# A change to a kernel

A Trainium2 kernel in raw Bass. Each change is traced through the code before it is run; then its result is given, and at the end why.

## The inputs

From the reference program:

~~~python
D_MODEL = 1024
BATCH = 1
SEQ = 512
DEPTH = 2
HEAD_DIM_ATTN = 64
N_HEADS_SB = 8
N_HEADS_DIL = 8
WIDTH_SB = N_HEADS_SB * HEAD_DIM_ATTN
WIDTH_DIL = N_HEADS_DIL * HEAD_DIM_ATTN
ATTN_WIDTH = WIDTH_SB + WIDTH_DIL
DIL_CONFIGS = ((128, 1), (512, 4), (2048, 16))
Q_BLOCK = 128
NUM_BUCKETS = 32
MAX_DISTANCE = 2048
N_HEADS_MLSTM = 8
HEAD_DIM_MLSTM = D_MODEL // N_HEADS_MLSTM
MLSTM_WIDTH = N_HEADS_MLSTM * HEAD_DIM_MLSTM
MLSTM_CHUNK = 128
CONV_WIDTH = 4
FORGET_BIAS_LO = 3.0
FORGET_BIAS_HI = 6.0
D_FF = 2816
N_EVEN = (DEPTH + 1) // 2
N_ODD = DEPTH // 2
EPS = 1e-6
RMS_EPS = 1e-6
LN_EPS = 1e-5
MIX_WIDTH = D_MODEL
POOL_WIDTH = MIX_WIDTH // 2
POOL_WINDOWS = (2, 4, 8, 16)
POOL_GROUPS = len(POOL_WINDOWS)
POOL_GROUP_DIM = POOL_WIDTH // POOL_GROUPS
SSM_WIDTH = MIX_WIDTH - POOL_WIDTH
SSM_GROUP_DIM = 16
SSM_GROUPS = SSM_WIDTH // SSM_GROUP_DIM
SSM_STATE = 64
DT_MIN = 0.001
DT_MAX = 0.1
CONV_CHANNELS = D_MODEL
CONV_KERNEL = 31
N_EVEN_2 = (DEPTH + 1) // 2
def setup_inputs(seed=0):
    out = dict(first_inputs(seed))
    for name, value in second_inputs(seed + 1).items():
        if name != "x":
            out[name + "_2"] = value
    return out
def setup_inputs(seed=0):
    import zlib
    import numpy as np
    out = dict(_drawn_inputs(seed))
    spreads = {}
    factors = {'mlstm_head_g': 21.919,
     'even_norm_2': 3.741,
     'pool_scale_2': 7.115,
     'ssm_log_dt_2': 41.688,
     'ssm_a_re_2': 64.0,
     'ssm_a_im_2': 37.752,
     'ssm_b_re_2': 55.376,
     'ssm_b_im_2': 50.432,
     'ssm_c_re_2': 54.648,
     'ssm_c_im_2': 51.72,
     'odd_norm_2': 4.361,
     'conv_b_2': 22.722,
     'conv_ln_g_2': 18.569,
     'conv_ln_b_2': 51.012}
    for name, (base, spread) in spreads.items():
        noise = np.random.default_rng([zlib.crc32(name.encode()), seed]).standard_normal(out[name].shape)
        drawn = base * np.exp(spread * noise) if base else spread * noise
        out[name] = jnp.asarray(drawn.astype(out[name].dtype))
    for name, factor in factors.items():
        out[name] = (out[name] * factor).astype(out[name].dtype)
    return out
~~~

## The kernel

This version passes the check below. Parts that the changes do not touch are left out, as marked.

~~~python
from contextlib import ExitStack
import numpy as np
import concourse.bass as bass
from concourse import mybir
F32 = mybir.dt.float32
F32R = mybir.dt.float32r
ALU = mybir.AluOpType
ACT = mybir.ActivationFunctionType
AX = mybir.AxisListType
P = 128
T = 512
D = 1024
# ... lines 13 to 20 left out
HEADS = 8
# ... lines 22 to 30 left out
CH = 2 * 16
NCH = T // STEP
# ... lines 33 to 37 left out
PACKED = 1280
# ... lines 39 to 78 left out
VEC = {}
# ... lines 80 to 89 left out
C_ID, C_TRI, C_ONE, C_INV = 0, P, 2 * P, 3 * P
# ... lines 91 to 101 left out
def build(nc, x_in, weights, vecs, consts, rel_bias, buckets, w_gates, pool_w, bst, cst, scratch, turn, park, out):
    ctx = ExitStack()
    with ctx:
        def sem(name):
            return ctx.enter_context(nc.semaphore(name))
        def chunks(ap, n=None):
            return ap.rearrange("p (a n) -> p a n", n=n or T)
# ... lines 109 to 111 left out
        X, XH, XL, HF, MIX = 0, 4096, 8192, 12288, 16384
# ... lines 113 to 117 left out
        x = chunks(place("x", X, 4096)[:, :])
        xh = chunks(place("xh", XH, 4096, F32R)[:, :])
        xl = chunks(place("xl", XL, 4096, F32R)[:, :])
        xs = place("xs", XH, 8192)
        xh_f = xh.bitcast(F32)
        sq = chunks(xs[:, 0:4096])
        hf_f = place("hf", HF, 4096)
        hf = chunks(hf_f[:, :])
        mix = place("mix", MIX, 24576)
        hh = chunks(place("hh", MIX, KF * T, F32R)[:, :])
        hl = chunks(place("hl", MIX + KF * T, KF * T, F32R)[:, :])
        raw = chunks(place("raw", RAW, RING * SLOT)[:, :], SLOT)
        wh = chunks(place("wh", WH, RING * SLOT, F32R)[:, :], SLOT)
        wl = chunks(place("wl", RAW, RING * SLOT, F32R)[:, :], SLOT)
# ... lines 132 to 141 left out
        small = sb("small", 320)
# ... lines 143 to 149 left out
        ident = cst_sb[:, C_ID:C_ID + P]
        negtri = cst_sb[:, C_TRI:C_TRI + P]
# ... lines 152 to 161 left out
        x_sq, root, rate_post, rate_pre, both = (cols[:, 4 * j:4 * j + 4] for j in range(5))
        gauge = chunks(xs[:, :])
        gauge_mix = chunks(region0(0, 16 * T))
        gauge0 = chunks(region0(0, 8 * T))
        def region(start, n):
            return mix[:, start:start + n]
        qkT = chunks(region(0, 16 * T))
        va = chunks(region(8192, 4 * T))
        vd = chunks(region(10240, 4 * T))
        strip = chunks(region(12288, HEADS * T))
        mqk = chunks(region(0, 16 * T))
        mv = region(8192, 4 * D).rearrange("p (a n) -> p a n", n=D)
        sigo = chunks(region(12288, KD * T))
        uin = chunks(region(0, 8 * T))
        zin = chunks(region(4096, 8 * T))
        cos_f, sin_f, dec_f = (region(8192 + NSTATE_T * NCH * j, NSTATE_T * NCH) for j in range(3))
        ut_f = region(14336, NSTATE_T * NCH)
        lag_f = [region(16384 + 2048 * q, 2048) for q in range(2)]
        toep_f = region(20480, 2048)
        y_hi = chunks(place("y_hi", MIX + 10240, 4 * T, F32R)[:, :])
        y_lo = chunks(place("y_lo", MIX + 12288, 4 * T, F32R)[:, :])
        y_hi_f = y_hi.bitcast(F32)
        gpad = region(0, KD * (T + PAD)).rearrange("p (a n) -> p a n", n=T + PAD)
        cc = chunks(region(4608, KD * T))
        zz = chunks(region(8704, KD * T))
        banks = ctx.enter_context(nc.psum_tensor("banks", [P, 8, T], F32))
# ... lines 188 to 272 left out
        a_ex = sem("a_ex")
        a_exp = sem("a_exp")
        a_ln = sem("a_ln")
        a_mx = sem("a_mx")
        a_odl = sem("a_odl")
        a_oev = sem("a_oev")
        a_oev2 = sem("a_oev2")
        a_osb = sem("a_osb")
        a_p = sem("a_p")
        a_rc = sem("a_rc")
        a_rl = sem("a_rl")
        a_s = sem("a_s")
        a_sadd = sem("a_sadd")
        a_spr = sem("a_spr")
        a_t = sem("a_t")
        a_tc = sem("a_tc")
        a_w = sem("a_w")
        a_z = sem("a_z")
# ... lines 291 to 375 left out
        NMX, LSUM, RL = 288, 296, 304
        def col(c, n=16):
            return small[:, c:c + n]
        spare = 2 * KF * T
        bk = region(spare, STRIP_W)
        rb = region(spare + 640, 8)
        lines = region(spare + 648, STRIP_W)
# ... lines 383 to 392 left out
            act.activation(lines[0:HEADS, :].rearrange("p (a n) -> p a n", a=2),
                           banks[0:HEADS, 4:6, 0:320], ACT.Copy).then_inc(prep_act, 1)
            act.wait_ge(prep_act, 1)
            act.dma_start(bass.AP(tensor=scratch.tensor, offset=scratch.offset, ap=[[STRIP_W, HEADS], [1, STRIP_W]]),
                          lines[0:HEADS, :]).then_inc(line_out, 16)
        def strip_copies(act):
            act.wait_ge(line_out, 16)
            row = HEADS * STRIP_W
            act.dma_start(bass.AP(tensor=scratch.tensor, offset=scratch.offset + row, ap=[[row, P], [1, row]]),
                          bass.AP(tensor=scratch.tensor, offset=scratch.offset, ap=[[0, P], [1, row]])
                          ).then_inc(strip_out, 16)
        def rates_scalar(act):
            act.activation(col(DT), vec[:, VEC["log_dt"]:VEC["log_dt"] + 16], ACT.Exp).then_inc(prep_exp, 1)
            act.wait_ge(prep_x, 1)
            act.activation(col(E1), col(XR), ACT.Exp).then_inc(prep_exp, 1)
            act.activation(col(SI), col(PHI), ACT.Sin, scale=TWO_PI).then_inc(prep_exp, 1)
            act.activation(col(S2), col(PHI), ACT.Sin, scale=TWO_PI / 2).then_inc(prep_exp, 1)
        chain = [0]
        def link(dve, ins):
            chain[0] += 1
            ins.then_inc(prep, 1)
            dve.wait_ge(prep, chain[0])
        def prep_vector(dve):
            link(dve, dve.memset(rb[NB_BUCKETS:LB, :], 1.0))
            dve.memset(inv_d, 1.0 / D)
            dve.memset(eps[:, 0:1], EPS_RMS)
            dve.memset(eps[:, 1:2], EPS_LN)
            dve.memset(negones[:, :], -1.0).then_inc(tiles_freed, FREE0)
            dve.memset(unused(), 0.0).then_inc(h_lo, 2)
            dve.memset(unused(), 0.0).then_inc(h_mul, 2)
        def credits_vector(dve):
            dve.memset(unused(), 0.0).then_inc(conv_act, 2)
        def halve_vector(dve):
            for c in (8, 40, 56, 88):
                dve.tensor_scalar(vec[:, c:c + 8], vec[:, c:c + 8], 0.5, None, ALU.mult).then_inc(halved, 1)
        def rates_vector(dve):
            are, aim = (vec[:, VEC[n]:VEC[n] + 16] for n in ("a_re", "a_im"))
            tt = dve.tensor_tensor
            ts = dve.tensor_scalar
            dve.wait_ge(prep_exp, 1)
            link(dve, tt(col(XR), are, col(DT), ALU.mult))
            link(dve, tt(col(TA), aim, col(DT), ALU.mult))
            link(dve, ts(col(TA), col(TA), float(1 / (2 * np.pi)), None, ALU.mult))
            link(dve, ts(col(TB), col(TA), ROUND, ROUND, ALU.add, ALU.subtract))
            tt(col(PHI), col(TA), col(TB), ALU.subtract).then_inc(prep_x, 1)
            dve.wait_ge(prep_x, 1)
            link(dve, ts(col(TA), col(XR), 0.5, -0.5, ALU.min, ALU.max))
            link(dve, dve.memset(col(SER), 1.0))
            for k in range(9, 1, -1):
                link(dve, dve.scalar_tensor_tensor(col(SER), col(SER), 1.0 / k, col(TA), ALU.mult, ALU.mult))
                link(dve, ts(col(SER), col(SER), 1.0, None, ALU.add))
            link(dve, tt(col(SER), col(SER), col(TA), ALU.mult))
            link(dve, tt(col(MASK), col(TA), col(XR), ALU.is_equal))
            link(dve, tt(col(SER), col(SER), col(MASK), ALU.mult))
            link(dve, ts(col(MASK), col(MASK), -1.0, 1.0, ALU.mult, ALU.add))
            dve.wait_ge(prep_exp, 4)
            link(dve, ts(col(E1), col(E1), -1.0, None, ALU.add))
            link(dve, tt(col(E1), col(E1), col(MASK), ALU.mult))
            link(dve, tt(col(EM), col(E1), col(SER), ALU.add))
            link(dve, ts(col(R_), col(EM), 1.0, None, ALU.add))
            link(dve, tt(col(S2), col(S2), col(S2), ALU.mult))
            link(dve, ts(col(CO), col(S2), -2.0, 1.0, ALU.mult, ALU.add))
            link(dve, tt(col(NR), col(EM), col(CO), ALU.mult))
            link(dve, dve.scalar_tensor_tensor(col(NR), col(S2), -2.0, col(NR), ALU.mult, ALU.add))
            link(dve, tt(col(NI), col(R_), col(SI), ALU.mult))
            link(dve, tt(col(DEN), are, are, ALU.mult))
            link(dve, tt(col(TA), aim, aim, ALU.mult))
            link(dve, tt(col(DEN), col(DEN), col(TA), ALU.add))
            link(dve, dve.reciprocal(col(DEN), col(DEN)))
            link(dve, tt(col(TA), col(NR), are, ALU.mult))
            link(dve, tt(col(TB), col(NI), aim, ALU.mult))
            link(dve, tt(col(TA), col(TA), col(TB), ALU.add))
            link(dve, tt(col(KRE), col(TA), col(DEN), ALU.mult))
            link(dve, tt(col(TA), col(NI), are, ALU.mult))
            link(dve, tt(col(TB), col(NR), aim, ALU.mult))
            link(dve, tt(col(TA), col(TA), col(TB), ALU.subtract))
            link(dve, tt(col(KIM), col(TA), col(DEN), ALU.mult))
        def evac(eng, name, n, fn):
            with eng.Fori(0, n // 4) as i:
                for m in range(4):
# ... lines 473 to 483 stand in the diff
        SCORE_BANK = (3, 3, 3, 4)
        ident_r, later_r = (place(n + "_r", HF + 3072 + P * j, P, F32R)[:, :] for j, n in enumerate(("ident", "later")))
        LEAST = 20.0
        later_mask = gain[:, 0:P]
        Z01 = banks[:, 0, :]
        Z23 = banks[:, 1:3, 0:384]
        def zcols(kb):
            return (banks[:, 0, :], banks[:, 1, 0:384], banks[:, 2, 0:256], banks[:, 2, 256:384])[kb]
        def packed(buf, kb):
            return buf[:, OFF[kb]:OFF[kb] + T - P * kb]
        def two(buf):
            return buf[:, 0:T], buf[:, T:PACKED].rearrange("p (a n) -> p a n", a=2)
        def values_out(act, half):
            act.wait_ge(blocks_done, BLK["attn.v"] + 4 * half + 4)
            act.wait_ge(tiles_freed, FREE0 + TILE["attn.v"] + 4 * half)
            for t in range(4):
                act.activation((va, vd)[half][:, t, :], banks[:, 4 + t, :], ACT.Copy,
                               scale=rate_pre[:, t:t + 1]).then_inc(tiles_freed, 1)
        def attention_in_scalar(act):
            for c in range(16):
                if c:
                    high_part(act, "attn.qk", c % 4, c - c % 4)
                if c == 4:
                    act.wait_ge(mask_loaded, 16)
                    act.wait_ge(xn_ready, SPLIT["attn"] + 8)
                    act.activation(ident_r, ident, ACT.Copy).then_inc(mask_turned, 1)
                    act.activation(later_r, later_mask, ACT.Copy).then_inc(mask_turned, 1)
            for s in range(4):
                high_part(act, "attn.v", s, 0)
            values_out(act, 0)
        def attention_in_vector(dve):
            dve.wait_ge(spread, EVENT["attn.pre"] + 1)
            link(dve, dve.tensor_copy(rstd[:, :], banks[:, 6, :]))
            for c in range(16):
                dve.wait_ge(blocks_done, BLK["attn.qk"] + c + 1)
                dve.scalar_tensor_tensor(qkT[:, c, :], lin[c % 4], 0.125 if c // 4 % 2 == 0 else 1.0, rstd[:, :],
                                         ALU.mult, ALU.mult).then_inc(tiles_freed, 1)
        UNITS = HEADS
        def head(u):
            return slice(64 * (u % 2), 64 * (u % 2) + 64)
        def other(u):
            return u + 1 - 2 * (u % 2)
# ... lines 526 to 531 stand in the diff
        def attention_tensor(pe, value_tiles):
            q_of, k_of = (lambda u, o=o: qkT[head(u), o + u // 2, :] for o in (0, 4))
            qd_of, kd_of = (lambda u, o=o: qkT[head(other(u)), o + u // 2, :] for o in (8, 12))
            def logit(u, kb):
                return pe.matmul(zcols(kb), k_of(u)[:, P * kb:P * (kb + 1)], q_of(u)[:, P * kb:T], start=(kb != 3),
                                 stop=False, skip_group_check=True)
            def hide_later(tiles):
                for kb in tiles:
                    last = pe.matmul(zcols(kb)[:, 0:P], ident_r, later_r, start=False, stop=False,
                                     skip_group_check=True)
                last.then_inc(a_z, 1)
            def score(u, j):
                if j == 0 and u:
# ... lines 545 to 552 stand in the diff
            def logits_and_scores(u):
                if u == 0:
                    pe.wait_ge(tiles_freed, FREE0 + TILE["attn.v"])
                    pe.wait_ge(mask_turned, 2)
                else:
                    pe.wait_ge(a_w, 2 * u - 1)
                logit(u, 1)
# ... lines 560 to 596 stand in the diff
                pe.wait_ge(a_tc, 4 * u + 4)
                if u % 2 == 0 and u:
                    pe.wait_ge(a_oev, u // 2)
                    pe.wait_ge(a_oev2, u // 2)
                for kb in range(4):
# ... lines 602 to 638 stand in the diff
                if u > 1:
# ... lines 640 to 703 stand in the diff
                n = P * (qb + 1)
# ... lines 705 to 733 stand in the diff
        pm = dm
        num_g = [region(21760 + T * j, T) for j in range(2)]
        ms_sel = region(22784, HEADS * P)[0:HEADS, :].rearrange("p (h n) -> p h n", n=P)
        cbuf = [hf[:, j, :] for j in range(2)]
        num_sq = cbuf
        gate_cols = hf_f[:, 1024:1088]
        ccols, ecols = (gate_cols[:, 32 * j:32 * j + 32].rearrange("p (s h) -> p s h", h=HEADS) for j in range(2))
        den, var, rate = ([hf_f[:, 1088 + 8 * j + 4 * e:1092 + 8 * j + 4 * e] for e in range(2)] for j in range(3))
        fac = [hf[:, 4 + e, :] for e in range(2)]
        HALF = P // 2
        F_ROWS = slice(32, 32 + HEADS)
        GATES = 32 + HEADS
        gates_hi, gates_lo = (place(n, HF + 1536 + GATES * KD * j, GATES * KD, F32R)[:, :]
                              for j, n in enumerate(("gates_hi", "gates_lo")))
        gates_hi_f = gates_hi.bitcast(F32)
        def both_gates(buf):
            wide = buf.rearrange("p (k c) -> p k c", k=KD)
            return wide[:, :, 0:HEADS], wide[:, :, F_ROWS]
        def gates_tensor(pe):
            pe.wait_ge(gates_split, 1)
            for k in range(KD):
                for w, v in ((gates_hi, xh), (gates_lo, xh), (gates_hi, xl)):
                    last = pe.matmul(banks[0:GATES, 4, :], w[:, GATES * k:GATES * (k + 1)], v[:, k, :],
                                     start=(k == 0 and w is gates_hi and v is xh), stop=(k == KD - 1 and v is xl))
            last.then_inc(g_pe, 1)
        def gate_columns_tensor(pe):
            pe.wait_ge(g_rows, 1)
            for s in range(4):
                pe.transpose(banks[:, 6, HEADS * s:HEADS * (s + 1)], c_row[:, P * s:P * (s + 1)],
                             ident[0:HEADS, 0:HEADS])
            pe.wait_ge(g_cols, 1)
            for s in range(4):
                last = pe.transpose(banks[:, 6, 32 + HEADS * s:32 + HEADS * (s + 1)], e_row[:, P * s:P * (s + 1)],
                                    ident[0:HEADS, 0:HEADS])
            last.then_inc(g_pe, 1)
        def mlstm_tensor(pe, memory_out):
            def spread_m(u):
                if u == 0:
                    pe.wait_ge(m_staged, 1)
                else:
                    pe.wait_ge(m_dm, u)
                pe.matmul(banks[:, 3, :], ms_sel[:, u, :], m_row, start=True, stop=True).then_inc(m_mb, 1)
            def products(u):
                if u:
                    pe.wait_ge(m_p, u)
                for kb in range(4):
                    last = pe.matmul(zcols(kb), mqk[:, HEADS + u, P * kb:P * (kb + 1)], mqk[:, u, P * kb:T],
                                     start=(kb != 3), stop=True, skip_group_check=True)
                last.then_inc(m_s, 1)
            def numerators(u):
                pe.wait_ge(m_pm, u + 1)
                if u > 1:
                    pe.wait_ge(m_ns, u - 1)
                for kb in range(4):
                    last = pe.matmul(banks[:, 4 + u % 2, P * kb:T], mv[:, kb, P * u:P * (u + 1)], packed(pm[u % 3], kb),
                                     start=(kb == 0), stop=(kb == 3), skip_group_check=True)
                last.then_inc(m_num, 1)
                if u:
                    pe.wait_ge(m_var, u)
                for qb in range(4):
                    for kb in range(qb + 1):
                        last = pe.matmul(banks[:, 6, HALF * qb:HALF * (qb + 1)],
                                         packed(pm[u % 3], kb)[:, P * (qb - kb):P * (qb - kb + 1)],
                                         ones[:, 0:HALF], start=(qb == 0), stop=(qb == 3 and kb == 3), skip_group_check=True)
                last.then_inc(m_nd, 1)
            def squares_m(u):
                pe.wait_ge(m_sqr, u + 1)
                for s in range(4):
                    last = pe.matmul(banks[:, 6, HALF * (4 + s):HALF * (5 + s)], num_sq[u % 2][:, P * s:P * (s + 1)],
                                     ones[:, 0:HALF],
                                     start=False, stop=(s == 3), skip_group_check=True)
                last.then_inc(m_ss, 1)
            def spread_rs(u):
                if u:
                    pe.wait_ge(m_fin, u)
                pe.wait_ge(m_rate, u + 1)
                spread_columns(pe, ps_n, rate[u % 2]).then_inc(m_rs, 1)
            pe.wait_ge(g_cols, 2)
            pe.wait_ge(tiles_freed, FREE0 + TILE["mlstm.o"] + 8)
            spread_m(0)
# ... lines 814 to 831 left out
        def mlstm_scalar(act):
# ... lines 833 to 840 left out
            def gate_step(n):
                if n == 0:
# ... lines 843 to 845 left out
                    act.activation(e_row, e_row, ACT.Exp, scale=-1.0).then_inc(g_act, 1)
                elif n == 1:
                    act.wait_ge(g_act, 2)
                    act.activation(e_row, e_row, ACT.Ln, bias=1.0).then_inc(g_act, 1)
                elif n == 2:
                    act.wait_ge(g_vec, 2)
                    act.activation(e_row, e_row, ACT.Exp, scale=-1.0).then_inc(g_act, 1)
# ... lines 853 to 871 left out
            def decays(u):
                act.wait_ge(m_dm, u + 1)
                act.activation(dm[u % 3], dm[u % 3], ACT.Exp, scale=-1.0).then_inc(m_d, 1)
# ... lines 875 to 882 left out
            def high_of(u):
                act.wait_ge(m_fin, u + 1)
                act.activation(xh[:, u, :], fac[u % 2], ACT.Copy).then_inc(m_hh, 1)
            decays(0)
            for u in range(HEADS + 2):
# ... lines 888 to 893 left out
                if u >= 2:
                    high_of(u - 2)
        def mlstm_vector(dve):
# ... lines 897 to 932 left out
            def distances(u):
# ... lines 934 to 936 left out
                for s in range(4):
                    last = ts(packed(dm[u % 3], s), banks[:, 3, P * s:T], ccols[:, s, u:u + 1], 0.0,
                              ALU.subtract, ALU.max)
                last.then_inc(m_dm, 1)
            def weigh(u):
                dve.wait_ge(m_d, u + 1)
                dve.wait_ge(m_s, u + 1)
                for part, z in enumerate((Z01, Z23)):
                    last = stt(two(pm[u % 3])[part], z, P ** -0.5, two(dm[u % 3])[part], ALU.mult, ALU.mult)
# ... lines 946 to 992 left out
        def mlstm_pool(pool):
# ... lines 994 to 1005 left out
            pool.tensor_copy(ms_sel, ident[0:HEADS, 0:HEADS].unsqueeze(2).to_broadcast([HEADS, HEADS, P])
                             ).then_inc(m_staged, 1)
            for u in range(HEADS + 2):
                if u < HEADS:
                    pool.wait_ge(m_p, u + 1)
                    for kb in range(4):
                        d = pm[u % 3][:, OFF[kb]:OFF[kb] + P]
# ... lines 1013 to 1019 left out
        b_raw = [region(22528 + T * q, T) for q in range(2)]
        c_raw = [region(23552 + T * q, T) for q in range(2)]
        lag_bf = [hf_f[:, 2048 * q:2048 * (q + 1)] for q in range(2)]
# ... lines 1023 to 1026 left out
        sig_e = [region(16384 + T * q, T) for q in range(2)]
        r_pool = [uin[:, 4 + g, :] for g in range(4)]
        GAIN_B, GAIN_C, DECAY = (0, 4 * NSTATE_T), (8 * NSTATE_T, 12 * NSTATE_T), 16 * NSTATE_T
        def by_tile(buf, n=NCH):
# ... lines 1031 to 1035 left out
        def gains_vector(dve):
# ... lines 1037 to 1044 left out
            def times(dst, u, v):
                link(tt(col(TA), u[0], v[0], ALU.mult))
                link(tt(col(TB), u[1], v[1], ALU.mult))
                link(tt(dst[0], col(TA), col(TB), ALU.subtract))
                link(tt(col(TA), u[0], v[1], ALU.mult))
                link(tt(col(TB), u[1], v[0], ALU.mult))
                link(tt(dst[1], col(TA), col(TB), ALU.add))
# ... lines 1052 to 1073 left out
        def piece_vector(dve, i):
            kind, b = i // 4, i % 4
            ts, tt = dve.tensor_scalar, dve.tensor_tensor
            one, two = piece_pair(i)
# ... lines 1078 to 1083 left out
            if kind == 0:
# ... lines 1085 to 1087 left out
                piece_link(dve, ts(two, one, ROUND, ROUND, ALU.add, ALU.subtract))
                piece_link(dve, tt(one, one, two, ALU.subtract))
                piece_link(dve, ts(two, one, 0.25, None, ALU.is_gt))
                dve.scalar_tensor_tensor(two, one, 0.25, two, ALU.add, ALU.subtract).then_inc(piece_made, 1)
# ... lines 1092 to 1097 left out
            part = slice(4 * CH * b, 4 * CH * (b + 1))
# ... lines 1099 to 1101 left out
            def v(which):
                return src[which][:, part].rearrange("p (t c) -> p t c", c=CH).unsqueeze(2).to_broadcast(shape)
# ... lines 1104 to 1110 left out
            tt(lagged(two), g(0), v(1), ALU.mult).then_inc(piece_step, 1)
            steps_made[0] += 1
            piece_link(dve, tt(lagged(tmp), g(1), v(0), ALU.mult))
            made = tt(two, two, tmp, second)
            if kind == 1:
                piece_link(dve, made)
                for q, buf in enumerate((one, two)):
                    last = dve.tensor_copy(src[q][:, part].rearrange("p (t c) -> p t c", c=CH),
# ... lines 1119 to 1121 left out
        def piece_scalar(act, i):
            one, two = piece_pair(i)
            act.wait_ge(piece_made, i + 1)
            if i < 4:
                act.activation(one, one, ACT.Sin, scale=TWO_PI)
                act.activation(two, two, ACT.Sin, scale=TWO_PI).then_inc(piece_sin, 1)
# ... lines 1128 to 1130 left out
        def parked_piece(sp, kind, q, dst, signal):
            sp.dma_start(dst.rearrange("p (b n) -> p b n", n=T),
                         park[4 * kind:4 * kind + 4, :, T * q:T * (q + 1)].rearrange("b p n -> p b n")
                         ).then_inc(signal, 16)
        def tables_back(sp):
            for slot in range(3):
                sp.wait_ge(piece_out[slot], 64)
            for q, dst in enumerate((sin_f, cos_f)):
                parked_piece(sp, 0, q, dst, tables_in)
# ... lines 1140 to 1146 left out
        def even_in_tensor(pe, first_three):
# ... lines 1148 to 1153 left out
            def turn_b(half):
                for q in range(2):
                    for r in range(2):
# ... lines 1157 to 1159 left out
                        for t in range(4):
                            last = pe.transpose(banks[:, 4 + 2 * q + r, NCH * t:NCH * (t + 1)],
                                                tile_of(lag_bf[q], 4 * group + t), ident)
# ... lines 1163 to 1169 left out
            def kernels():
                for n in range(NSTATE_T):
                    if n % 8 == 0:
                        pe.wait_ge(s_state, 3 + n // 8)
                    dst = banks[0:CH, 4 + n // 4, NCH * (n % 4):NCH * (n % 4 + 1)]
                    for q in range(2):
                        b0 = b_raw[q][:, CH * n:CH * (n + 1)]
                        pe.matmul(dst[:, 0:CH], b0, c_raw[q][:, CH * n:CH * (n + 1)], start=(q == 0), stop=(q == 1),
                                  skip_group_check=True)
                    for q in range(2):
                        b0 = b_raw[q][:, CH * n:CH * (n + 1)]
                        last = pe.matmul(dst[:, CH:NCH], b0, tile_of(lag_f[q], n)[:, 0:NCH - CH], start=(q == 0),
                                         stop=(q == 1), skip_group_check=True)
                    if n % 4 == 3:
                        last.then_inc(k_made, 1)
            def outputs(b):
                for j in range(4):
                    n = 4 * b + j
                    dst = banks[:, 4 + b, NCH * j:NCH * (j + 1)]
                    pe.matmul(dst, tile_of(toep_f, n), tile_of(ut_f, n), start=True, stop=False,
                              skip_group_check=True)
                    for q in range(2):
                        last = pe.matmul(dst[:, 1:NCH], tile_of(lag_f[q], n), tile_of(state[q], n)[:, 0:NCH - 1],
                                         start=False, stop=(q == 1), skip_group_check=True)
# ... lines 1194 to 1243 left out
        def even_scalar(act):
            for m in range(16):
# ... lines 1246 to 1251 left out
                elif m < 8:
# ... lines 1253 to 1270 left out
                if m == 12:
                    for b in range(4):
# ... lines 1273 to 1275 left out
                        act.dma_start(turn[1, P * b:P * (b + 1), :], ut_f[:, T * b:T * (b + 1)]).then_inc(y_out, 16)
# ... lines 1277 to 1311 left out
        def even_vector(dve):
# ... lines 1313 to 1353 left out
            for g, w in enumerate((2, 4, 8, 16)):
                u_g = uin[:, 4 + g, :]
                src, k = u_g, 1
                while k < w:
                    dst = win[steps % 2]
                    dve.tensor_copy(dst[:, 0:k], src[:, 0:k])
                    tt(dst[:, k:T], src[:, k:T], src[:, 0:T - k], ALU.add).then_inc(e_win, 1)
                    steps += 1
                    dve.wait_ge(e_win, steps)
                    src, k = dst, 2 * k
# ... lines 1364 to 1386 left out
        def even_load(pool):
            for dst, src in ((b_raw[0], bst[0]), (b_raw[1], bst[1]), (c_raw[0], cst[0]), (c_raw[1], cst[1])):
                pool.dma_start(dst, src).then_inc(e_loaded, 16)
# ... lines 1390 to 1408 left out
        def turn_u(sp):
            for b in range(4):
                sp.wait_ge(tiles_freed, FREE0 + TILE["even.in"] + b + 1)
                sp.dma_start(turn[0, P * b:P * (b + 1), :], uin[:, b, :]).then_inc(u_out, 16)
            sp.wait_ge(u_out, 64)
            for s in range(STEP):
                sp.dma_start(by_tile(ut_f)[CH * s:CH * (s + 1), :, :],
                             turn[0, :, NCH * s:NCH * (s + 1)].rearrange("(t c) n -> c t n", c=CH)
                             ).then_inc(u_in, 16)
        def turn_y(act):
            act.wait_ge(y_out, 64)
            for j in range(4):
                act.dma_start(by_tile(y_back)[CH * j:CH * (j + 1), :, :],
                              turn[1, :, NCH * j:NCH * (j + 1)].rearrange("(bl c) n -> c bl n", c=CH)
                              ).then_inc(y_in, 16)
        sig_o = chunks(region(12800, KD * T))
        total = region(16896, T)
        tap_acc = sig_o
        taps = [[region(17408 + T * (TAPS_POOL * q + j), T) for j in range(TAPS_POOL)] for q in range(2)]
        pe_sum = [rstd[:, :], acc[:, :]]
        LONG = T + 4
        moved = [buf.rearrange("p (q n) -> p q n", n=LONG) for buf in (region(21504, 4 * LONG), hf_f[:, 0:4 * LONG])]
        tap_mat = [hf_f[:, 4 * LONG + 512 * q:4 * LONG + 512 * (q + 1)].rearrange("p (s n) -> p s n", n=ROWS_TAP)
# ... lines 1432 to 1483 left out
        def odd_scalar(act):
# ... lines 1485 to 1493 left out
            def keep_pe_sum(c):
# ... lines 1495 to 1497 left out
                bias = VEC["conv_b"] + c
                act.activation(pe_sum[c % 2], banks[:, 6 + c % 2, :], ACT.Identity,
                               bias=vec[:, bias:bias + 1]).then_inc(pe_kept, 1)
            for b, (kind, c) in enumerate(ODD):
# ... lines 1502 to 1505 left out
                for other in range(KD):
                    if b == GATE_AT[other] + 1:
                        tap_products(other)
                    if b == GATE_AT[other] + (4 if other > 1 else 5) and other < KD - 1:
                        keep_pe_sum(other)
                if b == len(ODD) - 1:
                    for other in range(KD):
                        act.wait_ge(o_cen, other + 1)
                        act.activation(gpad[:, other, 0:T], cc[:, other, :], ACT.Square).then_inc(squares, 1)
# ... lines 1515 to 1522 left out
            act.activation(root, sums[1], ACT.Sqrt, bias=eps[:, 1:2]).then_inc(root_ready, 1)
            act.activation(unused(), inv_d, ACT.Silu)
            for c in range(KD + 1):
                if c < KD:
                    act.wait_ge(o_n, c + 1)
                    b = VEC["ln_b"] + c
                    act.activation(cc[:, c, :], cc[:, c, :], ACT.Silu, bias=vec[:, b:b + 1]).then_inc(o_s, 1)
# ... lines 1530 to 1585 left out
        def col_sum(pe, dst, chunk, first, last):
            for s in range(4):
                mm = pe.matmul(dst[:, P * s:P * (s + 1)], chunk[:, P * s:P * (s + 1)], inv_d.to_broadcast([P, P]),
                               start=(first and s == 0), stop=last, skip_group_check=True)
            return mm
        def spread_columns(pe, dst, rate):
            for s in range(4):
                last = pe.matmul(dst[:, P * s:P * (s + 1)], rate[:, s:s + 1].to_broadcast([P, P]), ident, start=True,
                                 stop=True, skip_group_check=True)
# ... lines 1595 to 1598 left out
        def branch_tensor(pe, name):
            p = POSTS.index(name)
# ... lines 1601 to 1622 left out
        def root_scalar(act, event, src):
            act.activation(root, src, ACT.Sqrt, bias=eps[:, 0:1]).then_inc(root_ready, 1)
# ... lines 1625 to 1627 left out
        def product3(pe, dst, q, t, in_hi, in_lo, first, last):
            cols = slice(t * P, (t + 1) * P)
            pe.matmul(dst, wh[:, q, cols], in_hi, start=first, stop=False)
            pe.matmul(dst, wl[:, q, cols], in_hi, start=False, stop=False)
            return pe.matmul(dst, wh[:, q, cols], in_lo, start=False, stop=last)
        def block_mm(pe, dst, q, hi, lo, n=KD, k0=0, total=KD):
            for k in range(n):
                last = product3(pe, dst, q, k, hi[:, k0 + k, :], lo[:, k0 + k, :], k0 + k == 0,
# ... lines 1636 to 1682 left out
        def _(pe):
# ... lines 1684 to 1708 left out
            def attention_out(chunk):
                pe.wait_ge(a_oev if chunk < 4 else a_oev2, chunk % 4 + 1)
# ... lines 1711 to 1730 left out
            def token_major(name, half, dst, freed):
                for b in range(4):
                    pe.wait_ge(w_split, BLK[name] + 4 * half + b + 1)
                    for kk in range(2):
                        k = 2 * b + kk
                        cols = slice(kk * T, (kk + 1) * T)
                        for t in range(4):
# ... lines 1738 to 1740 left out
                            pe.matmul(dst[t], xh[:, k, tok], wh[:, b, cols], start=(k == 0), stop=False)
                            pe.matmul(dst[t], xh[:, k, tok], wl[:, b, cols], start=False, stop=False)
                            last = pe.matmul(dst[t], xl[:, k, tok], wh[:, b, cols], start=False,
# ... lines 1744 to 1815 left out
        def _(act):
            def branch_out(name):
                p = POSTS.index(name)
# ... lines 1819 to 1934 left out
        def _(dve):
# ... lines 1936 to 1941 left out
            def post(name):
                p = POSTS.index(name)
# ... lines 1944 to 2067 left out
        def _(pool):
# ... lines 2069 to 2092 left out
            pool.dma_start(strip, skewed(scratch)).then_inc(strip_in, 16)
# ... lines 2094 to 2137 left out
            for b, (kind, c) in enumerate(ODD):
                if b == GATE_AT[KD - 1] + 4:
                    add_pe_sum(KD - 1)
                for other in TOTAL_AT.get(b, ()):
                    add_total(other)
# ... lines 2143 to 2146 left out
                for other in range(KD):
                    if b == GATE_AT[other] + 1:
                        add_tap(other, 1)
                        add_tap(other, 2)
                    if b == GATE_AT[other] + 2:
                        add_tap(other, 3)
                    if b == GATE_AT[other] + (4 if other > 1 else 5) and other < KD - 1:
                        add_pe_sum(other)
# ... lines 2155 to 2182 left out
def kernel(**inputs):
# ... lines 2184 to 2226 left out
    w8.append(w[[8 * "vgz".index(kind) + c for kind, c in ODD]])
# ... lines 2228 to 2265 left out
    turn = nc.dram_tensor("turn", (2, T, T), F32, kind="Internal").ap()
    park_ = nc.dram_tensor("park", (12, P, 2 * T), F32, kind="Internal").ap()
    out = nc.dram_tensor("out", (P, KD, T), F32, kind="ExternalOutput").ap()
    build(nc, *args, scratch, turn, park_, out)
    r = _run(nc, [arrays], core_ids=[0])
    return r.results[0]["out"].transpose(2, 1, 0).reshape(1, T, D)
~~~

## The check

Each version is built for the chip and then run in the instruction-level simulator with its race detector on. The run must end, and the outputs must be finite and agree with the reference within bounds. A version can fail by a data race, a semaphore race, a deadlock, NaN or inf, wrong values, a read of memory that it has not written, or a refusal by the build. The simulator fills memory that was never written with NaN and refuses most reads of bytes that still belong to an earlier tile.

## Change 1, to the kernel above

~~~diff
--- before.py
+++ after.py
@@ -473,11 +473,12 @@
                     high_part(eng, name, m, 4 * i)
                     eng.wait_ge(blocks_done, BLK[name] + m + 1 + 4 * i)
                     fn(i, m).then_inc(tiles_freed, 1)
-        wk = [region(19456 + PACKED * e, PACKED) for e in range(2)]
-        ab = [region(22016 + PACKED * e, PACKED) for e in range(2)]
+        pT = [chunks(region(16384 + 4 * T * e, 4 * T)) for e in range(2)]
+        wk = [region(20480 + PACKED * e, PACKED) for e in range(2)]
+        ab = region(23040, PACKED)
         sp_ = ab
-        pT = chunks(region(16384, 4 * T))
-        ssb = [hf_f[:, T * j:T * (j + 1)] for j in range(4)]
+        ssb = [[hf_f[:, T * j:T * (j + 1)] for j in range(4)],
+               [hf_f[:, 2944:3072], hf_f[:, 3328:3584], hf_f[:, 2560:2944], hf_f[:, 2048:2560]]]
         ROWS = (0, 1, 3, 2)
         TURN_BANK = (5, 4, 5, 4)
         V_BANKS = (5, 6, 7, 3)
@@ -526,6 +527,10 @@
         def attention_pool(pool):
             low_parts(pool, "attn.qk", True)
             low_parts(pool, "attn.v")
+        def taken(u):
+            return (0, 1, 3, 2) if u else (0, 1, 2, 3)
+        def nth(u, j):
+            return 4 * u + taken(u).index(j) + 1
         def score_place(j):
             n = P * (ROWS[j] + 1)
             return banks[:, SCORE_BANK[j], P:P + n] if j == 1 else banks[:, SCORE_BANK[j], 0:n]
@@ -545,8 +550,8 @@
                     pe.wait_ge(a_sadd, 4 * u)
                 elif j == 2:
                     pe.wait_ge(a_sadd, 4 * u + 2)
-                elif j == 3 and u:
-                    pe.wait_ge(a_tc, 4 * u)
+                elif j == 3 and u > 1:
+                    pe.wait_ge(a_tc, 4 * u - 4)
                 qb = ROWS[j]
                 pe.matmul(score_place(j), qd_of(u)[:, P * qb:P * (qb + 1)], kd_of(u)[:, 0:P * (qb + 1)],
                           start=(j != 1), stop=True, skip_group_check=True).then_inc(a_s, 1)
@@ -560,37 +565,39 @@
                 score(u, 0)
                 score(u, 1)
                 logit(u, 2)
+                if u:
+                    score(u, 3)
                 logit(u, 3)
                 hide_later((1, 2, 3))
                 if u:
                     pe.wait_ge(a_w, 2 * u)
                 logit(u, 0)
+                score(u, 2)
                 hide_later((0,))
-                score(u, 2)
-                if u:
-                    score(u, 3)
             def suffix_sums(u, tiles):
                 pe.wait_ge(a_spr, 2 * u + (1 if tiles[0] else 2))
                 for kb in tiles:
                     dst = zcols(kb)
-                    last = pe.matmul(dst, negtri, packed(sp_[u % 2], kb), start=False, stop=(kb == 3),
+                    last = pe.matmul(dst, negtri, packed(sp_, kb), start=False, stop=(kb == 3),
                                      skip_group_check=True)
                     for later in range(kb + 1, 4):
                         last = pe.matmul(dst[:, P * (later - kb):T - P * kb], negones[:, :],
-                                         packed(sp_[u % 2], later), start=False, stop=True, skip_group_check=True)
+                                         packed(sp_, later), start=False, stop=True, skip_group_check=True)
                 last.then_inc(a_rc, 1)
             def turn(u, j):
                 pe.wait_ge(a_p, 4 * u + j + 1)
                 if j >= 2:
                     pe.wait_ge(a_tc, 4 * u + j - 1)
                 elif j == 1:
-                    pe.wait_ge(a_sadd, 4 * u + 4)
+                    pe.wait_ge(a_sadd, nth(u + 1, 3) if u + 1 < UNITS else 4 * u + 4)
+                    if u + 1 == UNITS:
+                        pe.wait_ge(a_tc, 4 * u)
                 elif u:
                     pe.wait_ge(a_tc, 4 * u - 1)
                 qb = ROWS[j]
                 for kb in range(qb + 1):
-                    last = pe.transpose(banks[:, TURN_BANK[j], P * kb:P * (kb + 1)], ssb[qb][:, P * kb:P * (kb + 1)],
-                                        ident)
+                    last = pe.transpose(banks[:, TURN_BANK[j], P * kb:P * (kb + 1)],
+                                        ssb[u % 2][qb][:, P * kb:P * (kb + 1)], ident)
                 last.then_inc(a_t, 1)
             def both_values(u):
                 pe.wait_ge(a_w, 2 * u + 2)
@@ -602,37 +609,37 @@
                     mine = pe.matmul(banks[head(u), 6, P * kb:T], va[:, kb, 64 * u:64 * u + 64], packed(wk[u % 2], kb),
                                      start=(kb == 0), stop=(kb == 3), skip_group_check=True)
                     d = other(u)
-                    its = pe.matmul(banks[head(d), 7, P * kb:T], vd[:, kb, 64 * d:64 * d + 64], pT[:, kb, P * kb:T],
+                    its = pe.matmul(banks[head(d), 7, P * kb:T], vd[:, kb, 64 * d:64 * d + 64], pT[u % 2][:, kb, P * kb:T],
                                     start=(kb == 0), stop=(kb == 3), skip_group_check=True)
                 mine.then_inc(a_osb, 1)
                 its.then_inc(a_odl, 1)
             value_tiles(0)
-            for u in range(UNITS + 1):
+            for u in range(UNITS + 2):
                 if u < UNITS:
                     logits_and_scores(u)
                 if u == 0:
                     value_tiles(1)
                     pe.wait_ge(tiles_freed, FREE0 + TILE["attn.v"] + 8)
                     score(0, 3)
-                if u:
-                    both_values(u - 1)
+                if 1 <= u <= UNITS:
+                    for j in (1, 2, 3):
+                        turn(u - 1, j)
+                if u >= 2:
+                    both_values(u - 2)
                 if u < UNITS:
                     suffix_sums(u, (1, 2, 3))
                     turn(u, 0)
                     suffix_sums(u, (0,))
-                    for j in (1, 2, 3):
-                        turn(u, j)
         def attention_scalar(act):
-            def soften(u):
-                if u > 1:
-                    act.wait_ge(a_rc, 2 * (u - 1))
-                for part in (1, 0):
-                    act.wait_ge(a_z, 2 * u + 2 - part)
-                    act.activation(two(ab[u % 2])[part], Z23 if part else Z01, ACT.Exp).then_inc(a_ex, 1)
+            def soften(u, part):
+                if u:
+                    act.wait_ge(a_rc, 2 * u)
+                act.wait_ge(a_z, 2 * u + 2 - part)
+                act.activation(two(ab)[part], Z23 if part else Z01, ACT.Exp).then_inc(a_ex, 1)
             def logs(u):
                 for part in (1, 0):
                     act.wait_ge(a_abs, 2 * u + 2 - part)
-                    buf = two(ab[u % 2])[part]
+                    buf = two(ab)[part]
                     act.activation(buf, buf, ACT.Ln, bias=1.0).then_inc(a_ln, 1)
             def weights_of(u, part):
                 act.wait_ge(a_rc, 2 * u + 2 - part)
@@ -640,64 +647,68 @@
                     act.wait_ge(a_osb, u - 1)
                 act.activation(two(wk[u % 2])[part], Z23 if part else Z01, ACT.Exp).then_inc(a_w, 1)
             def exps(u, j):
-                act.wait_ge(a_mx, 4 * u + j + 1)
+                act.wait_ge(a_mx, nth(u, j))
                 qb = ROWS[j]
                 n = P * (qb + 1)
-                act.activation(ssb[qb][:, 0:n], ssb[qb][:, 0:n], ACT.Exp, bias=small[:, NMX + qb:NMX + qb + 1],
+                rows = ssb[u % 2][qb][:, 0:n]
+                act.activation(rows, rows, ACT.Exp, bias=small[:, NMX + qb:NMX + qb + 1],
                                accum_out=small[:, LSUM + qb:LSUM + qb + 1]).then_inc(a_exp, 1)
             def copy_turned(u, j):
                 act.wait_ge(a_t, 4 * u + j + 1)
-                if u:
-                    act.wait_ge(a_odl, u)
+                if u > 1:
+                    act.wait_ge(a_odl, u - 1)
                 qb = ROWS[j]
-                act.activation(pT[:, 0:qb + 1, P * qb:P * (qb + 1)],
+                act.activation(pT[u % 2][:, 0:qb + 1, P * qb:P * (qb + 1)],
                                banks[:, TURN_BANK[j], 0:P * (qb + 1)].rearrange("p (a n) -> p a n", n=P),
                                ACT.Copy).then_inc(a_tc, 1)
             def high_of(signal, bank, pair):
                 act.wait_ge(signal, 2 * pair + 2)
                 act.activation(xh[:, pair + 4 * (bank - 6), :], banks[:, bank, :], ACT.Copy).then_inc(a_oh, 1)
-            for u in range(UNITS + 1):
-                if u:
-                    copy_turned(u - 1, 2)
-                    copy_turned(u - 1, 3)
+            for u in range(UNITS + 2):
                 if u < UNITS:
-                    soften(u)
+                    soften(u, 1)
                     exps(u, 0)
+                    soften(u, 0)
                     logs(u)
                     exps(u, 1)
-                if u and u % 2 == 0:
-                    high_of(a_osb, 6, u // 2 - 1)
-                    high_of(a_odl, 7, u // 2 - 1)
-                if u < UNITS:
                     exps(u, 2)
                     if u == 0:
                         for s in range(4):
                             high_part(act, "attn.v", s, 4)
                         values_out(act, 1)
+                if 1 <= u <= UNITS:
+                    for j in (1, 2, 3):
+                        copy_turned(u - 1, j)
+                if u >= 3 and u % 2:
+                    high_of(a_osb, 6, (u - 3) // 2)
+                    high_of(a_odl, 7, (u - 3) // 2)
+                if u < UNITS:
                     weights_of(u, 1)
                     copy_turned(u, 0)
                     exps(u, 3)
                     weights_of(u, 0)
-                    copy_turned(u, 1)
         def attention_vector(dve):
             def spare_sum(u, part):
                 dve.wait_ge(a_ln, 2 * u + 2 - part)
-                buf = two(sp_[u % 2])[part]
+                buf = two(sp_)[part]
                 dve.tensor_tensor(buf, Z23 if part else Z01, buf, ALU.max).then_inc(a_spr, 1)
             def least(u, part):
                 dve.wait_ge(a_ex, 2 * u + 2 - part)
-                buf = two(ab[u % 2])[part]
+                buf = two(ab)[part]
                 dve.tensor_scalar(buf, buf, float(np.exp(LEAST)), None, ALU.min).then_inc(a_abs, 1)
             def add_bias(u, j):
                 qb = ROWS[j]
                 n = P * (qb + 1)
-                dve.wait_ge(a_s, 4 * u + max(j, 1) + 1)
-                if u:
-                    dve.wait_ge(a_t, 4 * u + j - 3)
-                dve.tensor_tensor(ssb[qb][:, 0:n], score_place(j), strip[:, other(u), T - n:T],
+                dve.wait_ge(a_s, nth(u, max(j, 1)))
+                if u > 1:
+                    dve.wait_ge(a_t, 4 * u + j - 7)
+                dve.tensor_tensor(ssb[u % 2][qb][:, 0:n], score_place(j), strip[:, other(u), T - n:T],
                                   ALU.add).then_inc(a_sadd, 1)
-                dve.wait_ge(a_sadd, 4 * u + j + 1)
-                dve.tensor_reduce(small[:, NMX + qb:NMX + qb + 1], ssb[qb][:, 0:n], AX.X, ALU.max,
+            def row_maximum(u, j):
+                qb = ROWS[j]
+                n = P * (qb + 1)
+                dve.wait_ge(a_sadd, nth(u, j))
+                dve.tensor_reduce(small[:, NMX + qb:NMX + qb + 1], ssb[u % 2][qb][:, 0:n], AX.X, ALU.max,
                                   negate=True).then_inc(a_mx, 1)
             def normalise(u, j):
                 qb = ROWS[j]
@@ -705,29 +716,41 @@
                 dve.wait_ge(a_exp, 4 * u + j + 1)
                 dve.reciprocal(small[:, RL + qb:RL + qb + 1], small[:, LSUM + qb:LSUM + qb + 1]).then_inc(a_rl, 1)
                 dve.wait_ge(a_rl, 4 * u + j + 1)
-                dve.tensor_scalar(ssb[qb][:, 0:n], ssb[qb][:, 0:n], small[:, RL + qb:RL + qb + 1], None,
+                rows = ssb[u % 2][qb][:, 0:n]
+                dve.tensor_scalar(rows, rows, small[:, RL + qb:RL + qb + 1], None,
                                   ALU.mult).then_inc(a_p, 1)
             def low_of(done, bank, pair, n):
                 dve.wait_ge(a_oh, n)
                 c = pair + 4 * (bank - 6)
                 dve.tensor_tensor(xl[:, c, :], banks[:, bank, :], xh_f[:, c, :], ALU.subtract).then_inc(done, 1)
             dve.wait_ge(strip_in, 16)
-            for u in range(UNITS + 1):
+            for u in range(UNITS + 2):
                 if u < UNITS:
                     add_bias(u, 0)
                     add_bias(u, 1)
+                    row_maximum(u, 0)
+                    row_maximum(u, 1)
+                    if u:
+                        add_bias(u, 3)
                     least(u, 1)
+                    if u:
+                        row_maximum(u, 3)
                     least(u, 0)
                     add_bias(u, 2)
+                    row_maximum(u, 2)
                     spare_sum(u, 1)
                     spare_sum(u, 0)
                     normalise(u, 0)
-                    add_bias(u, 3)
-                    for j in (1, 2, 3):
+                    if u == 0:
+                        add_bias(u, 3)
+                        row_maximum(u, 3)
+                    for j in (1, 2):
                         normalise(u, j)
-                if u and u % 2 == 0:
-                    low_of(a_oev, 6, u // 2 - 1, u - 1)
-                    low_of(a_oev2, 7, u // 2 - 1, u)
+                if u >= 3 and u % 2:
+                    low_of(a_oev, 6, (u - 3) // 2, u - 2)
+                    low_of(a_oev2, 7, (u - 3) // 2, u - 1)
+                if u < UNITS:
+                    normalise(u, 3)
         c_row, m_row, e_row = (region(16384 + T * j, T)[0:HEADS, :] for j in range(3))
         i_row, f_row, cum, one_row = (region(17920 + T * j, T)[0:HEADS, :] for j in range(4))
         dm = [region(17920 + PACKED * e, PACKED) for e in range(3)]
~~~

### Trace

1. Hunks in order.
 - Buffers: `pT` becomes two 2048-column buffers at 16384, `wk` moves to 20480, `ab`/`sp_` becomes one 1280-column buffer at 23040, and `ssb` gains a second set in `hf_f`.
 - Helpers `taken`/`nth` give the order 0,1,3,2 for u≥1.
 - `score`: the j=3 wait becomes `a_tc, 4 * u - 4` for u>1.
 - PE: score 3 moves between logits 2 and 3, score 2 goes before `hide_later((0,))`, turns 1..3 move to the next trip, and `both_values` lags by two.
 - `turn` j=1 waits on `nth(u + 1, 3)`.
 - ACT: `soften` is split by part, `copy_turned` waits on `a_odl, u - 1`, and `high_of` runs on odd u≥3.
 - DVE: `add_bias` is split from `row_maximum`, normalise 3 is last, and `low_of` runs on odd u≥3.

2. Space. `pT` spans 16384..20480, `wk` 20480..23040 and `ab` 23040..24320, inside mix's 24576; `strip` is 12288..16384. Nothing overlaps. The second `ssb` set has widths 128 (2944:3072), 256 (3328:3584), 384 (2560:2944) and 512 (2048:2560), matching n=128(qb+1). `ident_r` and `later_r` occupy 3072..3328, exactly the gap. Other users of hf 2048..3584 during attention, such as where `gain` lies, stand in lines left out.

3. `lines` sits at 23176..23816 and `bk` from 22528, under the new `ab` and `wk[1]`. The old `ab[0]` ended at 23296 and ACT wrote it first, at the same point. `act.wait_ge(line_out, 16)` is on ACT; where `strip_copies` is called is not printed.

4. Does single `ab` lose a reader? `suffix_sums(u,(0,))` reads all of `sp_` and makes a_rc 2u+2. The next write, `soften(u+1, …)`, waits `a_rc, 2 * u` with its own u, so 2u+2. For u=1 that is 2, after both sums of unit 0. DVE's accesses precede through a_spr. Ordered.

5. The a_z, a_ex and a_abs counts. PE makes 2u+1 after `hide_later((1,2,3))` and 2u+2 after `(0,)`. `soften(u,1)` waits 2u+1 and `soften(u,0)` waits 2u+2, in that order on ACT. `least`, `logs` and `spare_sum` keep part 1 first. The counts agree.

6. Score order. PE at u=0 issues 0,1,2 and then 3; at u≥1, 0,1,3,2. DVE's `add_bias` follows 0,1,2,3 at u=0 and 0,1,3,2 later, and `row_maximum` the same. So a_s, a_sadd and a_mx all follow `nth`: at u=1, j=3 gives 7 and j=2 gives 8. `exps(1,2)` waits a_mx 8 and `exps(1,3)` waits 7. ACT issues exps in order 0,1,2,3, so a_exp at `4 * u + j + 1` is right.

7. Bank 3. Scores 0 and 1 share it, and `add_bias(u,0)` waits `nth(u, 1)`=4u+2, after both. Score 2 waits a_sadd 4u+2, after both reads. Score(u+1,0) waits a_sadd 4u+4, after all four. No collision.

8. Bank 4 holds score 3 and turns 1 and 3. Can score(u,3) overwrite an uncopied turn? For u=2 the last turn there is turn(0,3), issued in trip 1; its copy makes a_tc 4, and the wait is 4·2−4=4. For u=1 no turn has used bank 4: turn(0,1) follows score(1,3) on PE, and score(1,0) has already waited a_sadd 4. Then turn(u,1) waits `nth(u + 1, 3)`=4u+7, the read of score(u+1,3), and copy(u−1,3) is covered by that score's own wait 4u. At the end turn(7,1) waits a_sadd 32 and a_tc 28, copy(6,3). Clean.

9. Bank 5 holds turns 0 and 2. turn(u,2) waits a_tc 4u+1 and turn(u,0) waits a_tc 4u−1, which is copy(u−1,2). ACT's copies run (0,0); (0,1),(0,2),(0,3); (1,0); so a_tc is 4u+j+1. PE's turn order is the same for a_t.

10. `ssb[u%2]` reuse. `add_bias(u,j)` waits a_t 4u+j−7 = 4(u−2)+j+1, the turn of unit u−2. At u=2, j=0 it is 1. Correct. `small` columns are not doubled: does row_maximum(u,j) overwrite NMX before exps(u−1,j) reads it? All of normalise(u−1,·), including the final `normalise(u, 3)`, waits a_exp before trip u. LSUM: exps(u,j) waits a_mx, which DVE gives after the a_rl waits of u−1. Ordered.

11. `pT[u%2]` reuse: copy_turned(u,·) waits a_odl u−1, so both_values(u−2) is done. `wk` waits `a_osb, u - 1`, the same unit. both_values(u) waits a_w 2u+2 and a_tc 4u+4, so every triangular block it reads is written: copy qb fills `0:qb + 1` at column P·qb.

12. Deadlock, middle trip u=4. PE first needs a_w 7, a_sadd 16, a_tc 12 and a_w 8, all from trip 3. score(4,2) needs a_sadd 18, which DVE gives from scores 0 and 1. DVE then gives sadd 19 from score 3, and `least` needs both softens; soften(4,0) needs hide 0, which needs only a_sadd 18. exps(4,0) between the softens needs a_mx 17, given before any `least`. exps(4,2) needs a_mx 20 after score 2, already issued. turn(3,1) needs a_sadd 19 and a_p 14; turn(3,3) needs a_tc 14, copied after exps(4,2). Neither exps(4,0..2) nor the copies of turns (3,1..3) need trip 4's suffix sums. both_values(2) needs a_oev 1, from DVE trip 3. Then suffix sums, weights_of(4,1), turn(4,0), copy, exps 3 and weights 0 follow. No cycle.

13. Trip 0: `add_bias(0, 3)` waits score(0,3), which waits values_out(1), issued by ACT after exps(0,2), which needs only row_maximum(0,2). suffix_sums follow score(0,3), and spare_sum precedes normalise(0,0). It proceeds.

14. Odd trip 3: both_values(1) makes a_osb and a_odl 2; high_of pair 0 waits 2; low_of waits a_oh 1 and 2 (u−2, u−1). ACT's bank-6 read ends before DVE's begins, which matters because the Trainium skill's PSUM page makes reader-against-reader on one bank a collision too. Trip 4's both_values(2) waits a_oev and a_oev2 of 1. Does low_of before normalise(3,3) stall ACT? high_of needs only PE's both_values(1), which needs a_tc 8 and a_w 4 and comes after turn(2,3), whose a_tc 10 copy precedes high_of. No.

15. Last trips. u=8: turns (7,1..3); copies wait a_odl 6, given by both_values(5) in trip 7. both_values(6) waits a_oev 3, from DVE trip 7. u=9: both_values(7), high_of and low_of pair 3, a_oh 7 and 8. `attention_out` needs counts up to 4, and pairs 0..3 give them.

16. Start flags: score(u,3) between logits 2 and 3 clears bank 4 only; bits for logit 3 belong to bank 2 and stay as logit 2's start left them. The skill's zero region, one bank by the written quadrants, supports that. Operand kinds are unchanged.

17. Weighing: every count traced agrees, and no cycle or bank clash appears. The riskiest new access is score(u,3) into bank 4 ahead of the previous unit's turns, closed by `pe.wait_ge(a_tc, 4 * u - 4)` and `nth(u + 1, 3)`. What remains is an unseen user of hf 2048..3584. The forecast is a pass.

Verdict before the run: it passes the check (chance of passing: 86 in 100).

### Result

The version passed the check. It also gave the right result on a Trainium2 chip.

## Why change 1 passed

A near version failed with a data race:

~~~text
PsumBankConflict: PSUM bank conflict (core 0): PE WRITE(banks) and the earlier Activation READ(banks) both use PSUM bank 4, partitions 0-31, and nothing orders them: the earlier instruction is Activation instruction #338 and engine PE is only synchronized with Activation instructions through #337.
Prior Instruction I-7794 : ACT Activation wait:S[a_odl]>=5 out=[dt.float32@mix_sb_54_set+16640:[[24576, 128], [512, 3], [1, 128]]] in=[dt.float32@banks_set+2048:[[4096, 128], [1, 384]], 0, 1, 0] func=ActivationFunctionType.Copy  update:S[a_tc]++1
[cut]
~~~

From that version to this one:

~~~diff
--- before.py
+++ after.py
@@ -591,4 +591,6 @@
                 elif j == 1:
                     pe.wait_ge(a_sadd, nth(u + 1, 3) if u + 1 < UNITS else 4 * u + 4)
+                    if u + 1 == UNITS:
+                        pe.wait_ge(a_tc, 4 * u)
                 elif u:
                     pe.wait_ge(a_tc, 4 * u - 1)
~~~

The easiest break is PSUM bank 4, shared by score 3 and turns 1 and 3. `turn(u,1)` must follow the ACT copy of `turn(u-1,3)`.

For units 1 to 6, PE issues `score(u+1,3)` before `turn(u,1)`, and its new wait, `pe.wait_ge(a_tc, 4 * u - 4)` with its own u, equals 4u for the turn's unit: that copy. For unit 7 no `score(8,3)` exists, and a_sadd 32 covers only DVE's read. Here the added `pe.wait_ge(a_tc, 4 * u)` asks for 28, the count of `copy_turned(6,3)`.

The near version lacks these two lines. Its message names an ACT Copy waiting `S[a_odl]>=5` (u=6), reading 384 columns at offset 2048 (bank 4) and writing 16640 = 16384 + 256 (qb=2, so j=3): `copy_turned(6,3)`. PE was synchronized only one instruction earlier, which fits `turn(7,0)`'s a_tc 27. The message does not name the PE write; `turn(7,1)` is likely. `both_values(6)` waits a_tc 28 only after those turns.

Before the change, `score(u,3)` waited a_tc 4u ahead of the same unit's turns. The rule is the checker's message; the Trainium skill's PSUM page also makes two engines on one bank and quadrant a collision.

The trace in hindsight. The forecast was right. Step 8 decided it: it followed bank 4 through u=1, u=2, the general unit and the end, and closed `turn(7,1)` with "a_sadd 32 and a_tc 28, copy(6,3)", the copy that the near version's message names and the turn whose wait the two lines add. Steps 2 and 17 left open other users of hf 2048..3584 in unprinted lines, and step 3 the place where `strip_copies` is called; the pass, in the simulator and on a chip, shows no fault from either in the runs made. The lines themselves remain unseen.

To carry over. When a software pipeline is shifted by a trip and a wait on the next unit's instruction stands in for an older wait, check the last unit, where that next instruction does not exist, for every reader of the shared PSUM bank.
